# A change to a kernel

A Trainium2 kernel in Tile. Each change is traced through the code before it is run; then its result is given, and at the end why.

## The inputs

From the reference program:

~~~python
D_MODEL = 1024
BATCH = 1
SEQ = 512
DEPTH = 2
DEC_BATCH = 8
DEC_SEQ = 1
PAST_LEN = 4096
PAGE_SIZE = 128
D_INNER = D_MODEL
N_HEADS = 4
HEAD_DIM = D_INNER // N_HEADS
MCONV_W = 4
CCONV_W = 31
CHUNK = 64
N_SPLITS = 7
EPS = 1e-6
kernel_name = "hybrid_mlstm_conformer_conv_decode_step"
_first_inputs = setup_inputs
~~~

The reference program's inputs, by name, type and shape:

~~~text
x_prompt: float32 [1, 512, 1024]
x_sample: float32 [8, 1, 1024]
c_prompt: float32 [1, 1024]
c_sample: float32 [8, 1024]
state_mlstm_C: float32 [2, 8, 4, 256, 256]
state_mlstm_n: float32 [2, 8, 4, 256]
state_mlstm_m: float32 [2, 8, 4]
state_mlstm_conv: float32 [2, 8, 3, 1024]
state_conv: float32 [2, 8, 30, 1024]
w_ada: float32 [2, 1024, 3072]
b_ada: float32 [2, 3072]
norm_w: float32 [2, 1024]
w_in: float32 [2, 1024, 7168]
mconv_w: float32 [2, 4, 1024]
mconv_b: float32 [2, 1024]
w_q: float32 [2, 4, 256, 256]
w_k: float32 [2, 4, 256, 256]
w_v: float32 [2, 4, 256, 256]
w_gate: float32 [2, 3072, 8]
b_gate: float32 [2, 8]
gn_w: float32 [2, 1024]
skip: float32 [2, 1024]
w_br_m: float32 [2, 1024, 1024]
cconv_w: float32 [2, 31, 1024]
cconv_b: float32 [2, 1024]
cln_w: float32 [2, 1024]
cln_b: float32 [2, 1024]
w_br_c: float32 [2, 1024, 1024]
w_out: float32 [2, 1024, 1024]
final_norm_w: float32 [1024]
~~~

## The kernel

This version passes the check below.

~~~python
from contextlib import ExitStack
import numpy as np
import concourse.bacc as bacc
import concourse.bass as bass
import concourse.tile as tile
from concourse import mybir
from concourse.bass_utils import run_bass_kernel_spmd
from concourse.masks import make_identity
F32 = mybir.dt.float32
F32R = mybir.dt.float32r
I32 = mybir.dt.int32
AF = mybir.ActivationFunctionType
ALU = mybir.AluOpType
AX = mybir.AxisListType
PSUM = bass.MemoryType.PSUM
DRAM = bass.MemoryType.DRAM
L = 2
D = 1024
KT = D // 128
TP = 512
TS = 8
T = TP + TS
HT = T // 2
QT = T // 4
H = 4
DH = 256
V1 = DH + 1
W4 = 4
W31 = 31
S0 = 24
EPS = 1e-6
NEG = -1e30
NPAIR = 40
RAWB = 2
S8B = 3
WB = 3
T5B = 4
LOW = 1000
KO = 5
O_BADA = 0
O_NORM = 24
O_WG = 0
O_MCB = O_WG + 192
O_GN = O_MCB + 8
O_SKIP = O_GN + 8
O_CCB = O_SKIP + 8
O_CLW = O_CCB + 8
O_CLB = O_CLW + 8
O_MCW = O_CLB + 8
O_CCW = O_MCW + KT * W4
NV = O_CCW + KT * W31
PR_GAB = 0
PR_XM = 8
PR_ZM = 12
PR_GMB = 16
PR_ZC = 24
PR_GC = 28
PR_BRC = 32
PR_OUT = 36
def build(nc, tc, ctx, ap):
    def pool(name, bufs=1, **kw):
        return ctx.enter_context(tc.tile_pool(name=name, bufs=bufs, **kw))
    const = pool("const")
    big = pool("big")
    wts = pool("wts")
    s8 = pool("s8")
    tmp = pool("tmp")
    sml = pool("sml")
    psp = pool("psp", space=PSUM)
    dr = pool("dr", space=DRAM)
    v, s, g, te = nc.vector, nc.scalar, nc.gpsimd, nc.tensor
    ident = const.tile([128, 128], F32, name="ident")
    make_identity(nc, ident)
    sel32 = const.tile([128, 32], F32, name="sel32")
    selt = tmp.tile([128, 32], F32, tag="t520", bufs=T5B, name="selt")
    v.tensor_tensor(out=sel32, in0=ident[:, 0:32], in1=ident[:, 32:64], op=ALU.add)
    v.tensor_tensor(out=selt, in0=ident[:, 64:96], in1=ident[:, 96:128], op=ALU.add)
    v.tensor_tensor(out=sel32, in0=sel32, in1=selt, op=ALU.add)
    unused = const.tile([128, 1], F32, name="unused")
    v.tensor_reduce(out=unused, in_=sel32[:, 0:S0], op=ALU.add, axis=AX.X)
    ones = const.tile([128, 128], F32, name="ones")
    v.memset(ones, 1.0)
    selg = const.tile([128, 48], F32, name="selg")
    v.memset(selg, 0.0)
    v.tensor_copy(selg[:, 0:16].rearrange("p (i h) -> p i h", i=4),
                  sel32[:, 0:4].unsqueeze(1).to_broadcast([128, 4, 4]))
    v.tensor_copy(selg[:, 32:48].rearrange("p (i h) -> p i h", i=4),
                  sel32[:, 4:8].unsqueeze(1).to_broadcast([128, 4, 4]))
    selr = const.tile([48, 16], F32R, name="selr")
    v.memset(selr.bitcast(F32), 0.0)
    s.copy(selr[0:16], ident[0:16, 0:16])
    s.copy(selr[32:48], ident[0:16, 0:16])
    identr = const.tile([128, 128], F32R, name="identr")
    s.copy(identr, ident)
    mneg0 = tmp.tile([128, 128], F32, tag="t520", bufs=T5B, name="mneg0")
    g.memset(mneg0, 0.0)
    g.affine_select(out=mneg0, in_=mneg0, pattern=[[1, 128]], compare_op=ALU.is_ge,
                    fill=NEG, base=0, channel_multiplier=-1)
    mneg = const.tile([128, 128], F32R, name="mneg")
    s.copy(mneg, mneg0)
    mk = const.tile([16, TP], F32, name="mk")
    g.memset(mk, 1.0)
    mkv = mk.rearrange("p (b c) -> p b c", b=4)
    g.affine_select(out=mkv, in_=mkv, pattern=[[4, 4], [0, 128]], compare_op=ALU.is_gt,
                    fill=0.0, base=4, channel_multiplier=-1)
    fnw = const.tile([128, KT], F32, name="fnw")
    nc.sync.dma_start(fnw, ap["fnw"])
    zq = const.tile([128, KT * TS * TS + 32], F32, name="zq")
    v.memset(zq, 0.0)
    ur = const.tile([48, TP], F32R, name="ur")
    v.memset(ur.bitcast(F32), 0.0)
    vtok = const.tile([128, V1], F32, name="vtok")
    v.memset(vtok, 1.0)
    def pm(name, tag="m", bufs=3):
        return psp.tile([128, 512], F32, tag=tag, bufs=bufs, name=name)
    HALF = (slice(0, HT), slice(HT, T))
    def t520(name):
        return tmp.tile([128, T], F32, tag="t520", bufs=T5B, name=name)
    def rsqrt(vv, shape, tag):
        yi = sml.tile(shape, I32, tag="yi" + tag, bufs=1, name="yi")
        t = sml.tile(shape, F32, tag="yt" + tag, bufs=1, name="yt")
        y = yi.bitcast(F32)
        v.tensor_scalar(out=yi, in0=vv.bitcast(I32), scalar1=-0.5, scalar2=1597463007.0,
                        op0=ALU.mult, op1=ALU.add)
        for _ in range(3):
            v.tensor_tensor(out=t, in0=y, in1=y, op=ALU.mult)
            v.scalar_tensor_tensor(out=t, in0=t, scalar=-0.5, in1=vv, op0=ALU.mult, op1=ALU.mult)
            v.scalar_tensor_tensor(out=y, in0=t, scalar=1.5, in1=y, op0=ALU.add, op1=ALU.mult)
        return y
    def split_w(src, n, w=1024):
        out = []
        for i in range(n):
            sl = wts.tile([128, w], F32, tag="raw", bufs=RAWB, name="raw")
            nc.sync.dma_start(sl, src[:, i * w:(i + 1) * w])
            hi = wts.tile([128, w], F32R, tag="whi", bufs=WB, name="whi")
            lo = wts.tile([128, w], F32R, tag="wlo", bufs=WB, name="wlo")
            s.copy(hi, sl)
            g.tensor_tensor(out=lo, in0=sl, in1=hi.bitcast(F32), op=ALU.subtract)
            out.append((hi, lo))
        return out
    def dense(w, xh, xl, nk, evac):
        hi, lo = w
        for c in range(2):
            p = pm("pd", "d")
            n = 0
            for k in range(nk):
                ws = slice(k * 128, (k + 1) * 128)
                for a, b in ((hi, xh), (hi, xl), (lo, xh)):
                    mm = te.matmul(p[:, 0:HT], a[:, ws], b[:, k, HALF[c]], start=(n == 0), stop=(n == 3 * nk - 1))
                    n += 1
            evac(HALF[c], p[:, 0:HT])
        return mm
    def col_sums(acc, src, first, last):
        for j in range(4):
            te.matmul(acc[32 * j:32 * j + 32, 0:QT], ones[:, 0:32], src[:, j * QT:(j + 1) * QT],
                      start=first, stop=last)
    def col_bcast(src, name):
        ps = []
        for c in range(2):
            p = pm(name)
            for j in range(2):
                te.matmul(p[:, j * QT:(j + 1) * QT],
                          ident[:, 64 * c + 32 * j:64 * c + 32 * j + 1].to_broadcast([128, 128]), src,
                          start=True, stop=True)
            ps.append(p[:, 0:HT])
        return ps
    def sum_sq(x):
        acc = pm("rms")
        for k in range(KT):
            sq = t520("sq")
            s.activation(sq, x[:, k, :], AF.Square)
            col_sums(acc, sq, k == 0, k == KT - 1)
        return acc
    def rstd_of(acc):
        var = sml.tile([128, QT], F32, tag="var", bufs=1, name="var")
        v.tensor_scalar(out=var, in0=acc[:, 0:QT], scalar1=1.0 / D, scalar2=EPS, op0=ALU.mult, op1=ALU.add)
        return rsqrt(var, [128, QT], "q")
    cT = const.tile([128, KT, 32], F32, name="cT")
    v.memset(cT, 0.0)
    cin = tmp.tile([128, KT, 9], F32, tag="t520", bufs=T5B, name="cin")
    nc.sync.dma_start(cin, ap["cT"])
    s.activation(cT[:, :, 0:9], cin, AF.Silu)
    def dense_pair(w0, w1, xh, xl, evac0, evac1, hook):
        accs = []
        for i, w in enumerate((w0, w1)):
            for c in range(2):
                p = pm("pd", "d") if i == 0 else pm("pd", "cv", 2)
                accs.append((w, c, p, (evac0, evac1)[i]))
        def step(acc, k):
            (hi, lo), c, p, _ = acc
            ws = slice(k * 128, (k + 1) * 128)
            for i, (a, b) in enumerate(((hi, xh), (hi, xl), (lo, xh))):
                te.matmul(p[:, 0:HT], a[:, ws], b[:, k, HALF[c]], start=(k == 0 and i == 0),
                          stop=(k == KT - 1 and i == 2))
        for k in range(KO):
            for acc in accs:
                step(acc, k)
            hook(k)
        for acc in accs:
            for k in range(KO, KT):
                step(acc, k)
            acc[3](HALF[acc[1]], acc[2][:, 0:HT])
    def ada_start(l):
        avec = sml.tile([128, 32], F32, tag="avec", bufs=2, name="avec")
        nc.sync.dma_start(avec, ap["avec"][l])
        mod = sml.tile([128, 24, 9], F32, tag="mod", bufs=2, name="mod")
        sa = sml.tile([128, KT, 9], F32, tag="sa", bufs=2, name="sa")
        return avec, mod, sa
    def ada_load(l, c, tag):
        raw = big.tile([128, 4, 2, 512], F32, tag=tag, name="wada")
        for kp in range(0, 4, 2):
            nc.sync.dma_start(raw[:, kp:kp + 2], ap["w_ada"][l, c, kp:kp + 2].rearrange("a p k c -> p a k c"))
        return raw
    def ada_chunk(l, adas, c, tag, ps=("m", 3)):
        return ada_mul(adas, c, ada_load(l, c, tag), ps)
    def ada_mul(adas, c, raw, ps=("m", 3)):
        vec, mod, sa = adas
        acc = pm("ada", *ps)
        for k in range(KT):
            r = 32 * (k % 4)
            te.matmul(acc[r:r + 32, :], cT[:, k, :], raw[:, k // 2, k % 2, :], start=(k < 4), stop=(k >= 4))
        asb = t520("asb")
        s.copy(asb[:, 0:512], acc)
        def tail():
            pt = pm("adat", *ps)
            ks = slice(c * 4, c * 4 + 4)
            for i in range(4):
                te.matmul(pt[:, i * 9:i * 9 + 9], asb[:, i * 128:(i + 1) * 128], sel32[:, 0:9], start=True, stop=True)
            v.tensor_tensor(out=mod[:, ks, :], in0=pt[:, 0:36].rearrange("p (m r) -> p m r", r=9),
                            in1=vec[:, O_BADA + c * 4:O_BADA + c * 4 + 4].unsqueeze(2).to_broadcast([128, 4, 9]),
                            op=ALU.add)
            if c in (2, 3):
                o = (c - 2) * 4
                v.scalar_tensor_tensor(out=sa[:, o:o + 4, :], in0=mod[:, ks, :], scalar=1.0,
                                       in1=vec[:, O_NORM + o:O_NORM + o + 4].unsqueeze(2).to_broadcast([128, 4, 9]),
                                       op0=ALU.add, op1=ALU.mult)
        return tail
    def pcol(vec, o, k):
        return vec[:, o + k:o + k + 1]
    def split_act(hi, lo, src, eng=None):
        s.copy(hi, src)
        (eng or v).tensor_tensor(out=lo, in0=src, in1=hi.bitcast(F32), op=ALU.subtract)
    x = big.tile([128, KT, T], F32, tag="xc", name="x")
    for k in range(0, KT, 2):
        nc.sync.dma_start(x[:, k:k + 2], ap["x"][:, k:k + 2])
    acc = sum_sq(x)
    x_src = ap["x"]
    adas = ada_start(0)
    for l in range(L):
        avec, mod, sa = adas
        if l == 0:
            raws = [ada_load(l, 2, "q"), ada_load(l, 0, "v")]
        w01 = split_w(ap["wst"][l, PR_GAB], 2)
        rb = col_bcast(rstd_of(acc), "rb")
        if l == 0:
            raws += [ada_load(l, 3, "k"), ada_load(l, 1, "q")]
            for k in range(KT):
                for c in range(2):
                    v.tensor_tensor(out=x[:, k, HALF[c]], in0=x[:, k, HALF[c]], in1=rb[c], op=ALU.mult)
            for i in range(2):
                ada_mul(adas, 2 - 2 * i, raws[i], ("d", 3))()
        hh = big.tile([128, KT, T], F32R, tag="hh", name="hh")
        hl = big.tile([128, KT, T], F32R, tag="hl", name="hl")
        def norm_in(k):
            t = t520("hx")
            if l == 0:
                s.activation(hh[:, k, 0:TP], x[:, k, 0:TP], AF.Identity, scale=sa[:, k, 0:1], bias=mod[:, k, 0:1])
                v.tensor_scalar(out=t[:, 0:TP], in0=x[:, k, 0:TP], scalar1=sa[:, k, 0:1], scalar2=mod[:, k, 0:1],
                                op0=ALU.mult, op1=ALU.add)
                v.tensor_tensor(out=hl[:, k, 0:TP], in0=t[:, 0:TP], in1=hh.bitcast(F32)[:, k, 0:TP], op=ALU.subtract)
            else:
                for c in range(2):
                    v.scalar_tensor_tensor(out=t[:, HALF[c]], in0=x[:, k, HALF[c]], scalar=sa[:, k, 0:1], in1=rb[c],
                                           op0=ALU.mult, op1=ALU.mult)
                s.activation(hh[:, k, 0:TP], t[:, 0:TP], AF.Identity, bias=mod[:, k, 0:1])
                v.scalar_tensor_tensor(out=hl[:, k, 0:TP], in0=t[:, 0:TP], scalar=mod[:, k, 0:1],
                                       in1=hh.bitcast(F32)[:, k, 0:TP], op0=ALU.add, op1=ALU.subtract)
            if k % 4 == 0:
                ks = slice(k, k + 4)
                hs = sml.tile([128, 4, TS], F32, tag="hs", bufs=2, name="hs")
                v.tensor_tensor(out=hs, in0=x[:, ks, TP:T], in1=sa[:, ks, 1:9], op=ALU.mult)
                if l:
                    v.tensor_tensor(out=hs, in0=hs, in1=rb[1][:, HT - TS:HT].unsqueeze(1).to_broadcast([128, 4, TS]),
                                    op=ALU.mult)
                v.tensor_tensor(out=hs, in0=hs, in1=mod[:, ks, 1:9], op=ALU.add)
                split_act(hh[:, ks, TP:T], hl[:, ks, TP:T], hs)
        def hook(k):
            if l == 0 and k == 1:
                raws.append(ada_mul(adas, 3, raws[2], ("d", 3)))
            if l == 0 and k == 3:
                raws.pop()()
                ada_mul(adas, 1, raws[3])()
                for k in range(4, KT):
                    norm_in(k)
        for k in range(KT if l else 4):
            norm_in(k)
        filler = []
        def fill(n):
            with tc.high_priority(offset=-LOW):
                for _ in range(min(n, len(filler))):
                    filler.pop(0)()
        vec = sml.tile([128, NV], F32, tag="vec", bufs=1, name="vec")
        nc.sync.dma_start(vec, ap["vec"][l])
        rows = sml.tile([48, 9], F32, tag="rows", bufs=1, name="rows")
        nc.sync.dma_start(rows, ap["rows"][l])
        u = None
        utail = sml.tile([128, KT, W31 - 1], F32, tag="utail", name="utail")
        def conv31_sample(k):
            us = sml.tile([128, W31, TS], F32, tag="us", bufs=2, name="us")
            nc.sync.dma_start(us[:, 0:W31 - 1], ap["conv"][l, k])
            v.tensor_copy(us[:, W31 - 1], u[:, k, TP:T])
            nc.sync.dma_start(ap["o_conv_s"][l, k], us[:, 1:W31])
            pr = tmp.tile([128, W31, TS], F32, tag="t520", bufs=T5B, name="upr")
            cw = vec[:, O_CCW + k * W31:O_CCW + (k + 1) * W31]
            v.tensor_tensor(out=pr, in0=us, in1=cw.unsqueeze(2).to_broadcast([128, W31, TS]), op=ALU.mult)
            v.tensor_reduce(out=u[:, k, TP:T], in_=pr.rearrange("p w b -> p b w"), op=ALU.add, axis=AX.X)
            v.tensor_scalar(out=u[:, k, TP:T], in0=u[:, k, TP:T], scalar1=pcol(vec, O_CCB, k), scalar2=None,
                            op0=ALU.add)
        def conv31_tasks(k):
            acc = []
            def wcol(sft):
                o = O_CCW + k * W31 + W31 - 1 - sft
                return vec[:, o:o + 1]
            def first():
                acc.extend(psp.tile([128, TP], F32, tag="cv", bufs=2, name="cv") for _ in range(2))
                v.tensor_scalar(out=acc[0], in0=u[:, k, 0:TP], scalar1=wcol(0), scalar2=pcol(vec, O_CCB, k),
                                op0=ALU.mult, op1=ALU.add)
            def second():
                v.memset(acc[1][:, 0:2], 0.0)
                v.tensor_scalar(out=acc[1][:, 2:TP], in0=u[:, k, 0:TP - 2], scalar1=wcol(2), scalar2=None,
                                op0=ALU.mult)
            def tap(a, sft):
                v.scalar_tensor_tensor(out=acc[a][:, sft:TP], in0=u[:, k, 0:TP - sft], scalar=wcol(sft),
                                       in1=acc[a][:, sft:TP], op0=ALU.mult, op1=ALU.add)
            def last():
                o = t520("co")
                v.scalar_tensor_tensor(out=o[:, 1:TP], in0=u[:, k, 0:TP - 1], scalar=wcol(1),
                                       in1=acc[1][:, 1:TP], op0=ALU.mult, op1=ALU.add)
                v.tensor_copy(u[:, k, 0:1], acc[0][:, 0:1])
                v.tensor_tensor(out=u[:, k, 1:TP], in0=acc[0][:, 1:TP], in1=o[:, 1:TP], op=ALU.add)
            return [first, second] + [lambda sft=sft: tap(1 - sft % 2, sft) for sft in range(3, W31)] + [last]
        def gab(k, raw=False, w=None):
            wb, wa = w or split_w(ap["wst"][l, PR_GAB + k], 2)
            sg = t520("sg")
            def evb(c, p):
                if raw:
                    s.copy(sg[:, c], p)
                else:
                    s.activation(sg[:, c], p, AF.Sigmoid)
            def eva(c, p):
                v.tensor_tensor(out=u[:, k, c], in0=p, in1=sg[:, c], op=ALU.mult)
            mm = None
            if w:
                dense_pair(wb, wa, hh, hl, evb, eva, hook)
            else:
                dense(wb, hh, hl, KT, evb)
                if raw:
                    s.activation(sg, sg, AF.Sigmoid)
                mm = dense(wa, hh, hl, KT, eva)
            g.tensor_copy(utail[:, k, :], u[:, k, TP - W31 + 1:TP])
            conv31_sample(k)
            filler.extend(conv31_tasks(k))
            if k == KT - 1:
                nc.sync.dma_start(ap["o_conv_p"][l], utail)
            return mm
        mtail = sml.tile([128, KT, W4 - 1], F32, tag="mtail", name="mtail")
        def proj(w, src, dst, h, sc):
            for m in range(2):
                wm = tuple(a[:, m * 256:(m + 1) * 256] for a in w)
                if sc is None:
                    dense(wm, src[:, 0], src[:, 1], 2, lambda c, p: s.copy(dst[:, 2 * h + m, c], p))
                else:
                    dense(wm, src[:, 0], src[:, 1], 2,
                          lambda c, p: s.activation(dst[:, 2 * h + m, c], p, AF.Copy, scale=sc))
        def do_xm(h):
            ws = split_w(ap["wst"][l, PR_XM + h], 2)
            xm = s8.tile([128, 2, T], F32, tag="s4", bufs=2, name="xm")
            xms = s8.tile([128, 2, 2, T], F32R, tag="s8", bufs=S8B, name="xms")
            acs = sml.tile([128, 2, TS], F32, tag="acs", bufs=2, name="acs")
            for j in range(2):
                k = 2 * h + j
                def ev(c, p):
                    s.copy(xm[:, j, c], p)
                    s.copy(xms[:, 0, j, c], p)
                dense(ws[j], hh, hl, KT, ev)
                v.tensor_tensor(out=xms[:, 1, j], in0=xm[:, j], in1=xms.bitcast(F32)[:, 0, j], op=ALU.subtract)
                g.tensor_copy(mtail[:, k, :], xm[:, j, TP - W4 + 1:TP])
                cw = O_MCW + k * W4
                ac = pm("ac")
                s.activation(ac, xm[:, j, 0:TP], AF.Copy, scale=vec[:, cw + 3:cw + 4])
                for sft in range(1, W4):
                    v.scalar_tensor_tensor(out=ac[:, sft:TP], in0=xm[:, j, 0:TP - sft],
                                           scalar=vec[:, cw + 3 - sft:cw + 4 - sft], in1=ac[:, sft:TP],
                                           op0=ALU.mult, op1=ALU.add)
                s.activation(xc[:, k, 0:TP], ac, AF.Silu, bias=pcol(vec, O_MCB, k))
            xw = sml.tile([128, 2, W4, TS], F32, tag="xw", bufs=2, name="xw")
            nc.sync.dma_start(xw[:, :, 0:W4 - 1], ap["mconv"][l, h])
            v.tensor_copy(xw[:, :, W4 - 1], xm[:, :, TP:T])
            nc.sync.dma_start(ap["o_mconv_s"][l, h], xw[:, :, 1:W4])
            xp = sml.tile([128, 2, W4, TS], F32, tag="xp", bufs=2, name="xp")
            cw = vec[:, O_MCW + 2 * h * W4:O_MCW + (2 * h + 2) * W4].rearrange("p (j w) -> p j w", j=2)
            v.tensor_tensor(out=xp, in0=xw, in1=cw.unsqueeze(3).to_broadcast([128, 2, W4, TS]), op=ALU.mult)
            v.tensor_reduce(out=acs, in_=xp.rearrange("p j w b -> p j b w"), op=ALU.add, axis=AX.X)
            for j in range(2):
                s.activation(xc[:, 2 * h + j, TP:T], acs[:, j], AF.Silu, bias=pcol(vec, O_MCB, 2 * h + j))
            return xms
        def do_v(h, xms):
            proj(split_w(ap["wqkv"][l, h][:, 1024:1536], 1, 512)[0], xms, vv, h, None)
        def do_qk(h):
            w = split_w(ap["wqkv"][l, h][:, 0:1024], 1)[0]
            xcs = s8.tile([128, 2, 2, T], F32R, tag="s8", bufs=S8B, name="xcs")
            for j in range(2):
                k = 2 * h + j
                s.copy(xcs[:, 0, j], xc[:, k, :])
                v.tensor_tensor(out=xcs[:, 1, j], in0=xc[:, k, :], in1=xcs.bitcast(F32)[:, 0, j], op=ALU.subtract)
                g.tensor_scalar(out=xc[:, k, :], in0=xc[:, k, :], scalar1=pcol(vec, O_SKIP, k), scalar2=1.0,
                                op0=ALU.mult, op1=ALU.mult)
            proj(tuple(a[:, 0:512] for a in w), xcs, q, h, None)
            proj(tuple(a[:, 512:1024] for a in w), xcs, kk, h, DH ** -0.5)
        u = big.tile([128, KT, T], F32, tag="u", name="u")
        gab(0, w=w01)
        if l == 0:
            gtails = [ada_chunk(l, adas, 4, "v"), ada_chunk(l, adas, 5, "k")]
        for tail in gtails:
            tail()
        xc = big.tile([128, KT, T], F32, tag="xc", name="xc")
        q = big.tile([128, KT, T], F32, tag="q", name="q")
        kk = big.tile([128, KT, T], F32, tag="k", name="kk")
        vv = big.tile([128, KT, T], F32, tag="v", name="vv")
        xms = {0: do_xm(0)}
        for h in range(H):
            if h + 1 < H:
                xms[h + 1] = do_xm(h + 1)
            else:
                gab(1)
            fill(10)
            do_v(h, xms.pop(h))
            do_qk(h)
            fill(8)
        nc.sync.dma_start(ap["o_mconv_p"][l], mtail)
        gsb = t520("gsb")
        g4 = s8.tile([48, 4, T], F32, tag="s8", bufs=S8B, name="g4")
        gif, ge, gw, logf = (g4[:, i, :] for i in range(4))
        sxt = s8.tile([48, 2 * T], F32, tag="s4", bufs=2, name="sxt")
        st = sxt[:, 0:TP]
        v.memset(st[0:32], 0.0)
        xe = sxt[0:4, T:T + 384].rearrange("p (a b c) -> p a b c", a=3, b=4)
        v.memset(xe, 0.0)
        srcs = [(t, k) for t in range(3) for k in range(KT)]
        for c in HALF:
            pg = pm("pg")
            for r in range(6):
                for j in range(4):
                    t, k = srcs[r * 4 + j]
                    o = O_WG + (t * 8 + k) * 8
                    te.matmul(pg[32 * j:32 * j + 32, 0:HT], vec[:, o:o + 32], (q, kk, vv)[t][:, k, c],
                              start=(r == 0), stop=(r == 5))
            s.copy(gsb[:, c], pg[:, 0:HT])
            pf = pm("pf")
            te.matmul(pf[0:48, 0:HT], selg, gsb[:, c], start=True, stop=True)
            s.activation(gif[0:48, c], pf[0:48, 0:HT], AF.Identity, bias=rows[:, 0:1])
        s.activation(ge[32:48], gif[32:48], AF.Abs)
        s.activation(ge[32:48], ge[32:48], AF.Exp, scale=-1.0)
        v.tensor_scalar(out=gw[32:48], in0=ge[32:48], scalar1=1.0, scalar2=None, op0=ALU.add)
        v.scalar_tensor_tensor(out=ge[32:48], in0=gw[32:48], scalar=-1.0, in1=ge[32:48],
                               op0=ALU.add, op1=ALU.subtract)
        s.activation(gw[32:48], gw[32:48], AF.Ln)
        v.tensor_tensor(out=gw[32:48], in0=gw[32:48], in1=ge[32:48], op=ALU.subtract)
        v.scalar_tensor_tensor(out=logf[0:16], in0=gif[32:48], scalar=0.0, in1=gw[32:48],
                               op0=ALU.min, op1=ALU.subtract)
        gi = gif[0:16]
        lf = logf[0:16]
        gF = gw[0:16, 0:TP]
        gm = ge[0:16, 0:TP]
        v.tensor_tensor_scan(out=gF, data0=mk, data1=lf[:, 0:TP], initial=0.0, op0=ALU.mult, op1=ALU.add)
        v.tensor_tensor_scan(out=gm, data0=lf[:, 0:TP], data1=gi[:, 0:TP], initial=0.0, op0=ALU.add, op1=ALU.max)
        nc.sync.dma_start(ap["o_m_p"][l], gm[0:4, TP - 1:TP])
        v.tensor_tensor(out=st[0:16], in0=gi[:, 0:TP], in1=gF, op=ALU.subtract)
        v.tensor_copy(st[32:48], gm)
        v.tensor_tensor(out=gF, in0=gF, in1=gm, op=ALU.subtract)
        v.tensor_copy(ur[0:16], gF)
        v.tensor_tensor(out=ur[32:48], in0=gF, in1=ur.bitcast(F32)[0:16], op=ALU.subtract)
        lms = sml.tile([16, TS], F32, name="lms")
        mn = sml.tile([16, TS], F32, name="mn")
        v.tensor_tensor(out=lms, in0=lf[:, TP:T], in1=rows[0:16, 1:9], op=ALU.add)
        v.tensor_tensor(out=mn, in0=lms, in1=gi[:, TP:T], op=ALU.max)
        nc.sync.dma_start(ap["o_m_s"][l], mn[0:4])
        sx = sml.tile([16, 3, TS], F32, name="sx")
        v.tensor_tensor(out=sx[:, 0], in0=lms, in1=mn, op=ALU.subtract)
        v.tensor_tensor(out=sx[:, 1], in0=gi[:, TP:T], in1=mn, op=ALU.subtract)
        v.tensor_scalar(out=sx[:, 2], in0=mn, scalar1=-1.0, scalar2=None, op0=ALU.mult)
        s.activation(sx, sx, AF.Exp)
        for hh_ in range(4):
            v.tensor_scalar(out=xe[:, :, hh_, S0:32], in0=sx[0:4], scalar1=ident[0:4, hh_:hh_ + 1],
                            scalar2=None, op0=ALU.mult)
        mm = gab(2, raw=True)
        pt = pm("pst")
        with tc.issue_after(mm.ins):
            for b in range(4):
                te.transpose(pt[:, b * 48:(b + 1) * 48], st[:, b * 128:(b + 1) * 128], ident[0:48, 0:48])
        stT = sml.tile([128, 4, 48], F32, name="stT")
        v.tensor_copy(stT, pt[:, 0:192].rearrange("p (b r) -> p b r", b=4))
        en = sml.tile([128, 4, 4], F32, name="en")
        s.activation(en, stT[:, :, 32:36], AF.Exp, scale=-1.0)
        psc = pm("psc")
        te.matmul(psc[:, 0:256], ones[0:4, :], xe[:, 0:2].rearrange("p a b c -> p (a b c)"), start=True, stop=True)
        for i in range(3):
            te.matmul(psc[:, 256 + 2 * i:258 + 2 * i], xe[:, i].rearrange("p b c -> p (b c)"), ones[0:4, 0:2],
                      start=True, stop=True)
        bc = sml.tile([128, 2, 4, TS], F32, name="bc")
        v.tensor_copy(bc, psc[:, 0:256].rearrange("p (a h c) -> p a h c", a=2, h=4)[:, :, :, S0:32])
        sp = sml.tile([128, 3], F32, name="sp")
        v.tensor_copy(sp, psc[:, 256:262].rearrange("p (a r) -> p a r", r=2)[:, :, 0])
        v.tensor_tensor(out=sp[:, 2:3], in0=sp[:, 2:3], in1=unused, op=ALU.add)
        pv_ = pm("pvt")
        for j in range(2):
            for h in range(H):
                te.matmul(pv_[32 * h:32 * h + 32, j * 128:(j + 1) * 128], vv[:, 2 * h + j, T - 32:T], ident,
                          start=True, stop=True)
        prod = tmp.tile([128, KT, 32], F32, tag="t520", bufs=T5B, name="prod")
        v.tensor_tensor(out=prod, in0=q[:, :, T - 32:T], in1=kk[:, :, T - 32:T], op=ALU.mult)
        for j in range(2):
            for h in range(H):
                te.matmul(pv_[32 * h:32 * h + 32, 256:258], prod[:, 2 * h + j, :], ones[:, 0:2],
                          start=(j == 0), stop=(j == 1))
        v.tensor_copy(vtok[:, 0:DH], pv_[:, 0:DH])
        qk = sml.tile([128, 1], F32, name="qk")
        v.tensor_copy(qk, pv_[:, 256:257])
        vsc = dr.tile([TS, H, V1], F32, name="vsc", tag="vsc", bufs=2)
        for h in range(H):
            nc.sync.dma_start(vsc[:, h, :], vtok[32 * h + S0:32 * h + 32, :])
        zz = zq[:, S0:S0 + KT * TS * TS].rearrange("p (k b c) -> p k b c", k=KT, b=TS)
        zdiag = bass.AP(zz.tensor, zz.offset, [zz.ap[0], [TS * TS, KT], [TS + 1, TS]])
        v.tensor_copy(zdiag, q[:, :, TP:T])
        wsk = sml.tile([128, H, 2, TS], F32, name="wsk")
        v.tensor_tensor(out=wsk, in0=kk[:, :, TP:T].rearrange("p (h j) b -> p h j b", h=H),
                        in1=bc[:, 1].unsqueeze(2).to_broadcast([128, H, 2, TS]), op=ALU.mult)
        qc = sml.tile([128, V1], F32, name="qc")
        def sample(b):
            cb = s8.tile([128, KT, V1], F32, tag="s8", bufs=S8B, name="cb")
            nc.sync.dma_start(cb, ap["C0"][l, b])
            vb = s8.tile([128, H, V1], F32, tag="s4", bufs=2, name="vb")
            nc.sync.dma_start(vb.rearrange("p h c -> p (h c)"),
                              vsc[b].rearrange("h c -> (h c)").partition_broadcast(128))
            p = pm("pqc")
            for j in range(2):
                for h in range(H):
                    k = 2 * h + j
                    o = (k * TS + b) * TS
                    te.matmul(p[32 * h:32 * h + 32, 0:V1], zq[:, o:o + 32], cb[:, k, :],
                              start=(j == 0), stop=(j == 1))
            if b == 0:
                v.tensor_copy(qc, p[:, 0:V1])
            else:
                v.tensor_tensor(out=qc, in0=qc, in1=p[:, 0:V1], op=ALU.add)
            for h in range(H):
                s.activation(cb[:, 2 * h:2 * h + 2, :], cb[:, 2 * h:2 * h + 2, :], AF.Copy,
                             scale=bc[:, 0, h, b:b + 1])
                for j in range(2):
                    v.scalar_tensor_tensor(out=cb[:, 2 * h + j, :], in0=vb[:, h, :], scalar=wsk[:, h, j, b:b + 1],
                                           in1=cb[:, 2 * h + j, :], op0=ALU.mult, op1=ALU.add)
            nc.sync.dma_start(ap["o_C_s"][l, b], cb)
        NG = 4 * H + 1
        hvs = [kk[:, 2 * h:2 * h + 2, :].rearrange("p a c -> p (a c)")[:, 0:4 * V1].rearrange(
            "p (a c) -> p a c", a=4) for h in range(H)]
        mv = sml.tile([128, NG, 2], F32, name="mv")
        dn = sml.tile([128, NG], F32, name="dn")
        scl = sml.tile([128, 2, NG], F32, name="scl")
        def stats(o, src, enx):
            n = src.shape[1]
            for a in range(n):
                bs = sml.tile([128, 6], F32, tag="bst", bufs=2, name="bst")
                v.bn_stats(bs, src[:, a, 0:DH])
                v.bn_aggr(mv[:, o + a], bs)
            den = src[:, :, DH]
            v.scalar_tensor_tensor(out=dn[:, o:o + n], in0=den, scalar=-1.0, in1=enx, op0=ALU.mult, op1=ALU.max)
            v.tensor_tensor(out=dn[:, o:o + n], in0=dn[:, o:o + n], in1=den, op=ALU.max)
        def norm_scales():
            v.tensor_scalar(out=dn, in0=dn, scalar1=1e21, scalar2=EPS ** 0.5, op0=ALU.min, op1=ALU.mult)
            v.tensor_tensor(out=dn, in0=dn, in1=dn, op=ALU.mult)
            v.tensor_tensor(out=dn, in0=dn, in1=mv[:, :, 1], op=ALU.add)
            y = rsqrt(dn, [128, NG], "g")
            v.tensor_copy(scl[:, 0], y)
            v.scalar_tensor_tensor(out=scl[:, 1], in0=mv[:, :, 0], scalar=-1.0, in1=y, op0=ALU.mult, op1=ALU.mult)
        def normalise(o, src):
            for a in range(src.shape[1]):
                g.tensor_scalar(out=src[:, a, 0:DH], in0=src[:, a, 0:DH], scalar1=scl[:, 0, o + a:o + a + 1],
                                scalar2=scl[:, 1, o + a:o + a + 1], op0=ALU.mult, op1=ALU.add)
        NB = [TP - 128 * i for i in range(4)]
        OB = [0, 512, 896, 1152]
        def mlstm(h):
            v1 = tmp.tile([128, 4, V1], F32, tag="v1", bufs=1, name="v1")
            g.memset(v1[:, :, DH:V1], 1.0)
            P = tmp.tile([128, 1280], F32, tag="P", bufs=1, name="P")
            ws = sml.tile([128, 4], F32, tag="wsl", bufs=2, name="wsl")
            for i in range(4):
                n, t0 = NB[i], 128 * i
                pu = pm("pu")
                p = pm("pds")
                r = 4 * i + h
                te.matmul(pu[:, 0:n], selr[:, r:r + 1].to_broadcast([48, 128]), ur[:, t0:TP],
                          start=True, stop=False)
                te.matmul(pu[:, 0:128], identr, mneg, start=False, stop=True)
                for j in range(2):
                    te.matmul(p[:, 0:n], kk[:, 2 * h + j, t0:t0 + 128], q[:, 2 * h + j, t0:TP],
                              start=(j == 0), stop=(j == 1))
                dd = t520("dd")
                s.activation(dd[:, 0:n], pu[:, 0:n], AF.Exp, bias=stT[:, i, r:r + 1])
                v.tensor_tensor(out=P[:, OB[i]:OB[i] + n], in0=dd[:, 0:n], in1=p[:, 0:n], op=ALU.mult)
                v.tensor_copy(ws[:, i:i + 1], dd[:, n - 1:n])
            def tok_major(src, a):
                p = pm("ptok")
                for b in range(2):
                    for j in range(2):
                        o = (b * 2 + j) * 128
                        t0 = (2 * a + b) * 128
                        te.transpose(p[:, o:o + 128], src[:, 2 * h + j, t0:t0 + 128], ident)
                return p
            for a in range(2):
                p = tok_major(vv, a)
                s.copy(v1[:, 2 * a:2 * a + 2, 0:DH], p.rearrange("p (b c) -> p b c", b=2))
            kw = []
            for a in range(2):
                p = tok_major(kk, a)
                kt = tmp.tile([128, 2, DH], F32, tag="t520", bufs=T5B, name="kw")
                for b in range(2):
                    s.activation(kt[:, b, :], p[:, b * 256:(b + 1) * 256], AF.Copy,
                                 scale=ws[:, 2 * a + b:2 * a + b + 1])
                    kw.append(kt[:, b, :])
            hv = hvs[h]
            for lb in range(4):
                p = pm("ppv")
                for i in range(lb + 1):
                    o = OB[i] + (lb - i) * 128
                    te.matmul(p[:, 0:V1], P[:, o:o + 128], v1[:, i, :], start=(i == 0), stop=(i == lb))
                s.copy(hv[:, lb], p[:, 0:V1])
            for j in range(2):
                p = pm("pcf")
                for i in range(4):
                    te.matmul(p[:, 0:V1], kw[i][:, j * 128:(j + 1) * 128], v1[:, i, :],
                              start=(i == 0), stop=(i == 3))
                cf = tmp.tile([128, V1], F32, tag="t520", bufs=T5B, name="cf")
                s.copy(cf, p[:, 0:V1])
                nc.sync.dma_start(ap["o_C_p"][l, h, :, j], cf)
            stats(4 * h, hv, en[:, :, h])
        def mlstm_out(h):
            hv = hvs[h]
            for j in range(2):
                pt = pm("pth")
                for a in range(4):
                    te.transpose(pt[:, a * 128:(a + 1) * 128], hv[:, a, j * 128:(j + 1) * 128], ident)
                xs = xc[:, 2 * h + j, 0:TP]
                v.scalar_tensor_tensor(out=xs, in0=pt, scalar=pcol(vec, O_GN, 2 * h + j), in1=xs,
                                       op0=ALU.mult, op1=ALU.add)
        for h in range(H):
            mlstm(h)
            sample(2 * h)
            sample(2 * h + 1)
            if h:
                gab(h + 2)
            fill(16)
        s1 = sml.tile([128, 1], F32, name="s1")
        v.tensor_tensor(out=s1, in0=sp[:, 1:2], in1=qk, op=ALU.mult)
        nt = tmp.tile([128, V1], F32, tag="t520", bufs=T5B, name="nt")
        v.tensor_scalar(out=nt, in0=vtok, scalar1=s1, scalar2=None, op0=ALU.mult)
        v.scalar_tensor_tensor(out=nt, in0=qc, scalar=sp[:, 0:1], in1=nt, op0=ALU.mult, op1=ALU.add)
        hn = nt.unsqueeze(1)
        stats(4 * H, hn, sp[:, 2:3])
        norm_scales()
        normalise(4 * H, hn)
        pt = pm("pths")
        for j in range(2):
            te.transpose(pt[:, j * 128:(j + 1) * 128], hn[:, 0, j * 128:(j + 1) * 128], ident)
        hsm = sml.tile([128, H, 2, TS], F32, name="hsm")
        for j in range(2):
            v.tensor_tensor(
                out=hsm[:, :, j, :],
                in0=pt[:, j * 128:(j + 1) * 128].rearrange("p (h c) -> p h c", h=H)[:, :, S0:32],
                in1=vec[:, O_GN:O_GN + 8].rearrange("p (h j) -> p h j", j=2)[:, :, j:j + 1].to_broadcast(
                    [128, H, TS]), op=ALU.mult)
        v.tensor_tensor(out=xc[:, :, TP:T], in0=xc[:, :, TP:T], in1=hsm.rearrange("p h j b -> p (h j) b"),
                        op=ALU.add)
        gab(6)
        for h in range(H):
            normalise(4 * h, hvs[h])
        for h in range(H):
            mlstm_out(h)
        gab(7)
        hmh = big.tile([128, KT, T], F32R, tag="q", name="hmh")
        hml = big.tile([128, KT, T], F32R, tag="k", name="hml")
        for m0 in range(0, KT, 2):
            ws = split_w(ap["wst"][l, PR_ZM + m0 // 2], 2)
            for j in range(2):
                m = m0 + j
                sz = t520("sz")
                dense(ws[j], hh, hl, KT, lambda c, p: s.activation(sz[:, c], p, AF.Silu))
                v.tensor_tensor(out=xc[:, m, :], in0=xc[:, m, :], in1=sz, op=ALU.mult)
                split_act(hmh[:, m, :], hml[:, m, :], xc[:, m, :])
                fill(10)
        def layer_norm():
            acc = pm("lnm")
            for k in range(KT):
                col_sums(acc, u[:, k, :], k == 0, k == KT - 1)
            mean = sml.tile([128, QT], F32, tag="mean", bufs=1, name="mean")
            v.tensor_scalar(out=mean, in0=acc[:, 0:QT], scalar1=1.0 / D, scalar2=None, op0=ALU.mult)
            mb = col_bcast(mean, "mb")
            acc = pm("lnv")
            for k in range(KT):
                for c in range(2):
                    v.tensor_tensor(out=u[:, k, HALF[c]], in0=u[:, k, HALF[c]], in1=mb[c], op=ALU.subtract)
                sq = t520("lsq")
                s.activation(sq, u[:, k, :], AF.Square)
                col_sums(acc, sq, k == 0, k == KT - 1)
            rb = col_bcast(rstd_of(acc), "lrb")
            for k in range(KT):
                for c in range(2):
                    v.scalar_tensor_tensor(out=u[:, k, HALF[c]], in0=u[:, k, HALF[c]], scalar=pcol(vec, O_CLW, k),
                                           in1=rb[c], op0=ALU.mult, op1=ALU.mult)
                s.activation(u[:, k, :], u[:, k, :], AF.Silu, bias=pcol(vec, O_CLB, k))
        mrg = big.tile([128, KT, T], F32, tag="v", name="mrg")
        for m in range(KT):
            wg, wb = split_w(ap["wst"][l, PR_GMB + m], 2)
            sg = t520("sgm")
            dense(wg, hh, hl, KT, lambda c, p: s.activation(sg[:, c], p, AF.Sigmoid))
            dense(wb, hmh, hml, KT,
                  lambda c, p: v.tensor_tensor(out=mrg[:, m, c], in0=p, in1=sg[:, c], op=ALU.mult))
            fill(16)
        sgc = big.tile([128, KT, T], F32, tag="k", name="sgc")
        for m0 in range(0, KT, 2):
            ws = split_w(ap["wst"][l, PR_GC + m0 // 2], 2)
            for j in range(2):
                mm = dense(ws[j], hh, hl, KT, lambda c, p: s.activation(sgc[:, m0 + j, c], p, AF.Sigmoid))
            fill(16)
            if m0 == 2:
                fill(1000)
                with tc.issue_after(mm.ins):
                    layer_norm()
        zh = big.tile([128, KT, T], F32R, tag="xc", name="zh")
        zl = big.tile([128, KT, T], F32R, tag="q", name="zl")
        for m0 in range(0, KT, 2):
            ws = split_w(ap["wst"][l, PR_ZC + m0 // 2], 2)
            for j in range(2):
                m = m0 + j
                sz = t520("szc")
                dense(ws[j], hh, hl, KT, lambda c, p: s.activation(sz[:, c], p, AF.Silu))
                v.tensor_tensor(out=u[:, m, :], in0=u[:, m, :], in1=sz, op=ALU.mult)
                split_act(zh[:, m, :], zl[:, m, :], u[:, m, :])
        mh = big.tile([128, KT, T], F32R, tag="hh", name="mh")
        ml = big.tile([128, KT, T], F32R, tag="hl", name="ml")
        for m0 in range(0, KT, 2):
            ws = split_w(ap["wst"][l, PR_BRC + m0 // 2], 2)
            for j in range(2):
                m = m0 + j
                t = t520("yc")
                dense(ws[j], zh, zl, KT,
                      lambda c, p: v.tensor_tensor(out=t[:, c], in0=p, in1=sgc[:, m, c], op=ALU.mult))
                v.tensor_tensor(out=mrg[:, m, :], in0=mrg[:, m, :], in1=t, op=ALU.add)
                split_act(mh[:, m, :], ml[:, m, :], mrg[:, m, :])
        x = big.tile([128, KT, T], F32, tag="xc", name="xr")
        if l + 1 < L:
            xd = dr.tile([128, KT, T], F32, name="xd")
            adas = ada_start(l + 1)
        acc = pm("rmsn")
        for m0 in range(0, KT, 2):
            ws = split_w(ap["wst"][l, PR_OUT + m0 // 2], 2)
            for j in range(2):
                m = m0 + j
                xo = t520("xo")
                nc.sync.dma_start(xo, x_src[:, m, :])
                gate = mod[:, 16 + m, 0:1]
                ts_ = sml.tile([128, TS], F32, tag="ots", bufs=2, name="ots")
                def ev(c, p):
                    n = HT if c is HALF[0] else HT - TS
                    v.scalar_tensor_tensor(out=x[:, m, c.start:c.start + n], in0=p[:, 0:n], scalar=gate,
                                           in1=xo[:, c.start:c.start + n], op0=ALU.mult, op1=ALU.add)
                    if n < HT:
                        v.tensor_tensor(out=ts_, in0=p[:, n:HT], in1=mod[:, 16 + m, 1:9], op=ALU.mult)
                        v.tensor_tensor(out=x[:, m, TP:T], in0=ts_, in1=xo[:, TP:T], op=ALU.add)
                dense(ws[j], mh, ml, KT, ev)
                if l + 1 < L:
                    nc.sync.dma_start(xd[:, m, :], x[:, m, :])
                sq = t520("sqo")
                s.activation(sq, x[:, m, :], AF.Square)
                col_sums(acc, sq, m == 0, m == KT - 1)
            if l + 1 < L and m0 in (4, 6):
                tail()
            if l + 1 < L and m0 in (2, 4):
                tail = ada_chunk(l + 1, adas, *((2, "q"), (3, "v"))[m0 // 4])
        if l + 1 < L:
            tails = [ada_chunk(l + 1, adas, 0, "k"), ada_chunk(l + 1, adas, 1, "u")]
            for tail in tails:
                tail()
            gtails = [ada_chunk(l + 1, adas, 4, "q"), ada_chunk(l + 1, adas, 5, "v")]
            x_src = xd
    rb = col_bcast(rstd_of(acc), "frb")
    for k in range(KT):
        for c in range(2):
            v.scalar_tensor_tensor(out=x[:, k, HALF[c]], in0=x[:, k, HALF[c]], scalar=fnw[:, k:k + 1], in1=rb[c],
                                   op0=ALU.mult, op1=ALU.mult)
        nc.sync.dma_start(ap["o_y"][:, k, :], x[:, k, :])
OUTS = {
    "o_y": (128, KT, T),
    "o_C_p": (L, H, 128, 2, V1),
    "o_m_p": (L, H, 1),
    "o_mconv_p": (L, 128, KT, W4 - 1),
    "o_conv_p": (L, 128, KT, W31 - 1),
    "o_C_s": (L, TS, 128, KT, V1),
    "o_m_s": (L, H, TS),
    "o_mconv_s": (L, H, 128, 2, W4 - 1, TS),
    "o_conv_s": (L, KT, 128, W31 - 1, TS),
}
def lay_out(i):
    i = {k: np.asarray(a) for k, a in i.items()}
    c = np.ascontiguousarray
    def feat(a):
        return c(np.moveaxis(a.reshape(a.shape[:-1] + (KT, 128)), -1, 0))
    def vecs(a):
        return np.moveaxis(a.reshape(L, -1, 128), 2, 1)
    def blocks(w):
        n = w.shape[2] // 128
        return np.transpose(w.reshape(L, KT, 128, n, 128), (0, 3, 2, 1, 4)).reshape(L, n, 128, 1024)
    x = np.concatenate([i["x_prompt"][0], i["x_sample"][:, 0]], axis=0)
    cc = np.concatenate([i["c_prompt"], i["c_sample"]], axis=0)
    win = blocks(i["w_in"])
    xm, zm, ga, gb, zc, gm, gc = [win[:, 8 * n:8 * n + 8] for n in range(7)]
    brm, brc, out = (blocks(i[n]) for n in ("w_br_m", "w_br_c", "w_out"))
    def inter(a, b):
        return np.stack([a, b], axis=2).reshape(L, 16, 128, 1024)
    st = np.concatenate([inter(gb, ga), xm, zm, inter(gm, brm), zc, gc, brc, out], axis=1)
    st = np.transpose(st.reshape(L, NPAIR, 2, 128, 1024), (0, 1, 3, 2, 4)).reshape(L, NPAIR, 128, 2048)
    wqkv = np.stack([i["w_q"], i["w_k"], i["w_v"]], axis=2)
    wqkv = wqkv.reshape(L, H, 3, 2, 128, 2, 128)
    wqkv = np.transpose(wqkv, (0, 1, 4, 2, 5, 3, 6)).reshape(L, H, 128, 1536)
    w_ada = i["w_ada"].reshape(L, 4, 2, 128, 6, 512)
    w_ada = np.transpose(w_ada, (0, 4, 1, 3, 2, 5))
    wg = np.transpose(i["w_gate"].reshape(L, 24, 128, 8), (0, 2, 1, 3)).reshape(L, 128, 192)
    def taps(a, w):
        return np.transpose(a.reshape(L, w, KT, 128), (0, 3, 2, 1)).reshape(L, 128, KT * w)
    avec = np.concatenate([vecs(i["b_ada"]), vecs(i["norm_w"])], axis=2)
    vec = np.concatenate([wg, vecs(i["mconv_b"]), vecs(i["gn_w"]),
                          vecs(i["skip"]), vecs(i["cconv_b"]), vecs(i["cln_w"]), vecs(i["cln_b"]),
                          taps(i["mconv_w"], W4), taps(i["cconv_w"], W31)], axis=2)
    rows = np.zeros((L, 48, 9), np.float32)
    rows[:, 0:16, 0] = np.tile(i["b_gate"][:, 0:4], (1, 4))
    rows[:, 32:48, 0] = np.tile(i["b_gate"][:, 4:8], (1, 4))
    rows[:, 0:16, 1:9] = np.tile(np.swapaxes(i["state_mlstm_m"], 1, 2), (1, 4, 1))
    C0 = np.concatenate([i["state_mlstm_C"], i["state_mlstm_n"][..., None]], axis=-1)
    C0 = np.transpose(C0.reshape(L, TS, H, 2, 128, V1), (0, 1, 4, 2, 3, 5)).reshape(L, TS, 128, KT, V1)
    conv = np.transpose(i["state_conv"].reshape(L, TS, W31 - 1, KT, 128), (0, 3, 4, 2, 1))
    mconv = np.transpose(i["state_mlstm_conv"].reshape(L, TS, W4 - 1, H, 2, 128), (0, 3, 5, 4, 2, 1))
    r = {"x": np.moveaxis(feat(x), 1, 2), "cT": np.moveaxis(feat(cc), 1, 2),
         "w_ada": w_ada, "vec": vec, "avec": avec, "rows": rows, "fnw": np.ascontiguousarray(i["final_norm_w"].reshape(KT, 128).T),
         "wst": st, "wqkv": wqkv, "C0": C0, "conv": conv, "mconv": mconv}
    return {k: c(a) for k, a in r.items()}
def take_out(r):
    y = np.transpose(r["o_y"], (2, 1, 0)).reshape(T, D)
    cp = np.swapaxes(r["o_C_p"], 2, 3).reshape(L, 1, H, DH, V1)
    cs = np.transpose(r["o_C_s"].reshape(L, TS, 128, H, 2, V1), (0, 1, 3, 4, 2, 5)).reshape(L, TS, H, DH, V1)
    mcp = np.transpose(r["o_mconv_p"], (0, 3, 2, 1)).reshape(L, 1, W4 - 1, D)
    ccp = np.transpose(r["o_conv_p"], (0, 3, 2, 1)).reshape(L, 1, W31 - 1, D)
    mcs = np.transpose(r["o_mconv_s"], (0, 5, 4, 1, 3, 2)).reshape(L, TS, W4 - 1, D)
    ccs = np.transpose(r["o_conv_s"], (0, 4, 3, 1, 2)).reshape(L, TS, W31 - 1, D)
    outs = (y[None, 0:TP], y[TP:T, None],
            cp[..., 0:DH], cp[..., DH], r["o_m_p"].reshape(L, 1, H), mcp, ccp,
            cs[..., 0:DH], cs[..., DH], np.swapaxes(r["o_m_s"], 1, 2), mcs, ccs)
    return tuple(np.ascontiguousarray(o) for o in outs)
def kernel(**inputs):
    arrays = lay_out(inputs)
    nc = bacc.Bacc("TRN2", target_bir_lowering=False, num_devices=1, dynamic_dma_scratch_size=1024)
    ap = {n: nc.dram_tensor(n, a.shape, mybir.dt.from_np(a.dtype), kind="ExternalInput").ap()
          for n, a in arrays.items()}
    for n, shape in OUTS.items():
        ap[n] = nc.dram_tensor(n, shape, F32, kind="ExternalOutput").ap()
    with tile.TileContext(nc, schedule_with_timeline_sim=True) as tc, ExitStack() as ctx:
        build(nc, tc, ctx, ap)
    r = run_bass_kernel_spmd(nc, [arrays], core_ids=[0])
    return take_out(r.results[0])
~~~

## The check

Each version is built for the chip and then run in the instruction-level simulator with its race detector on. The run must end, and the outputs must be finite and agree with the reference within bounds. A version can fail by a data race, a semaphore race, a deadlock, NaN or inf, wrong values, a read of memory that it has not written, or a refusal by the build. The simulator fills memory that was never written with NaN and refuses most reads of bytes that still belong to an earlier tile. Tile gives a tile its slot at its first write; tiles of one tag take their slots in the order in which the code first writes them, while other ready work may be reordered; a deadlock over slots is found when the kernel is built.

## Change 1, to the kernel above

~~~diff
--- before.py
+++ after.py
@@ -206,10 +206,14 @@
         mod = sml.tile([128, 24, 9], F32, tag="mod", bufs=2, name="mod")
         sa = sml.tile([128, KT, 9], F32, tag="sa", bufs=2, name="sa")
         return avec, mod, sa
+    def ada_tile(tag):
+        return big.tile([128, 4, 2, 512], F32, tag=tag, name="wada")
+    def ada_half(l, c, raw, kp):
+        nc.sync.dma_start(raw[:, kp:kp + 2], ap["w_ada"][l, c, kp:kp + 2].rearrange("a p k c -> p a k c"))
     def ada_load(l, c, tag):
-        raw = big.tile([128, 4, 2, 512], F32, tag=tag, name="wada")
+        raw = ada_tile(tag)
         for kp in range(0, 4, 2):
-            nc.sync.dma_start(raw[:, kp:kp + 2], ap["w_ada"][l, c, kp:kp + 2].rearrange("a p k c -> p a k c"))
+            ada_half(l, c, raw, kp)
         return raw
     def ada_chunk(l, adas, c, tag, ps=("m", 3)):
         return ada_mul(adas, c, ada_load(l, c, tag), ps)
@@ -421,6 +425,8 @@
         gab(0, w=w01)
         if l == 0:
             gtails = [ada_chunk(l, adas, 4, "v"), ada_chunk(l, adas, 5, "k")]
+        else:
+            gtails.append(ada_mul(adas, *raws.pop(0)))
         for tail in gtails:
             tail()
         xc = big.tile([128, KT, T], F32, tag="xc", name="xc")
@@ -760,6 +766,7 @@
         if l + 1 < L:
             xd = dr.tile([128, KT, T], F32, name="xd")
             adas = ada_start(l + 1)
+            raws = [(2, ada_load(l + 1, 2, "u"))]
         acc = pm("rmsn")
         for m0 in range(0, KT, 2):
             ws = split_w(ap["wst"][l, PR_OUT + m0 // 2], 2)
@@ -776,21 +783,25 @@
                     if n < HT:
                         v.tensor_tensor(out=ts_, in0=p[:, n:HT], in1=mod[:, 16 + m, 1:9], op=ALU.mult)
                         v.tensor_tensor(out=x[:, m, TP:T], in0=ts_, in1=xo[:, TP:T], op=ALU.add)
-                dense(ws[j], mh, ml, KT, ev)
+                mm = dense(ws[j], mh, ml, KT, ev)
                 if l + 1 < L:
+                    if m % 2 == 0:
+                        raws.append(((3, 0, 1, 4)[m // 2], ada_tile("qkvu"[m // 2])))
+                    with tc.issue_after(mm.ins):
+                        ada_half(l + 1, *raws[-1], m % 2 * 2)
                     nc.sync.dma_start(xd[:, m, :], x[:, m, :])
                 sq = t520("sqo")
                 s.activation(sq, x[:, m, :], AF.Square)
                 col_sums(acc, sq, m == 0, m == KT - 1)
-            if l + 1 < L and m0 in (4, 6):
+            if l + 1 < L and m0 in (2, 4):
                 tail()
-            if l + 1 < L and m0 in (2, 4):
-                tail = ada_chunk(l + 1, adas, *((2, "q"), (3, "v"))[m0 // 4])
+            if l + 1 < L and m0 < 4:
+                tail = ada_mul(adas, *raws.pop(0))
         if l + 1 < L:
-            tails = [ada_chunk(l + 1, adas, 0, "k"), ada_chunk(l + 1, adas, 1, "u")]
-            for tail in tails:
+            for tail in [ada_mul(adas, *raws.pop(0)) for _ in range(2)]:
                 tail()
-            gtails = [ada_chunk(l + 1, adas, 4, "q"), ada_chunk(l + 1, adas, 5, "v")]
+            raws.append((5, ada_load(l + 1, 5, "q")))
+            gtails = [ada_mul(adas, *raws.pop(0))]
             x_src = xd
     rb = col_bcast(rstd_of(acc), "frb")
     for k in range(KT):
~~~

### Trace

1. The hunks in order.
 - `ada_load` is split into `ada_tile(tag)`, which requests a `big` tile, and `ada_half(l, c, raw, kp)`, which does one 2-row DMA on `nc.sync`.
 - After `gab(0, w=w01)` in layer 1, `gtails.append(ada_mul(adas, *raws.pop(0)))`. This touches PSUM tag `m` and SBUF tag `t520`.
 - Before the output loop, `raws = [(2, ada_load(l + 1, 2, "u"))]`, in `big` tag `u`.
 - In the output loop, `mm = dense(...)`; each even m requests a tile of tag `"qkvu"[m // 2]` for chunk `(3, 0, 1, 4)[m // 2]`; each m loads a half under `tc.issue_after(mm.ins)`.
 - Tails run at m0 = 2, 4; `ada_mul` runs after m0 = 0, 2.
 - After the loop: two `ada_mul`s with their tails, a load of chunk 5 into `q`, and `gtails` from one more `ada_mul`.

2. The split load. `ada_half` takes (l, c, raw, kp) and copies `w_ada[l, c, kp:kp + 2]` into `raw[:, kp:kp + 2]`. `ada_load` calls it with kp 0 and 2, so all four rows are written as before. The output loop calls `ada_half(l + 1, *raws[-1], m % 2 * 2)`: kp = 0 for even m, 2 for odd m. Could a pop come between an even m and the next odd m and shift `raws[-1]`? The pop stands after the `for j` loop, so both halves go to one tile.

3. The list by hand at l = 0. Start: [2u].
 - m = 0 appends (3, q) and loads rows 0:2; m = 1 loads rows 2:4. No tail at m0 = 0; pop gives 2u, multiplied. List [3q].
 - m0 = 2: m = 2 appends (0, k). `tail()` finishes chunk 2. Pop gives 3q. List [0k].
 - m0 = 4: appends (1, v). `tail()` finishes chunk 3. No pop. List [0k, 1v].
 - m0 = 6: appends (4, u). No tail, no pop. List [0k, 1v, 4u].
 - After the loop two pops give 0 and 1, both tails run; list [4u]. Then (5, q) is appended, and the pop gives 4. List [5q].
 - Layer 1 pops 5 after `gab(0)`. Chunks 2, 3, 0, 1, 4, 5 are each loaded in full and multiplied once. The row halves that `raw[:, k // 2, k % 2, :]` reads are all written earlier in code.

4. Consumers of the chunk results. In layer 1 `norm_in` reads `sa` (written by chunks 2 and 3) and `mod` 0 to 7 (chunks 0 and 1). Those four tails all run inside layer 0's code, before layer 1 starts. `mod` 16 to 23 (chunks 4 and 5) is read by `gate` and `ots` in layer 1's output loop, while `for tail in gtails` runs right after `gab(0)`. Does the appended tail join the right list? `gtails` was rebound at the end of layer 0 to the one tail of chunk 4, and the append makes it two. At l = 0 the other branch builds its own list. Inside layer 0's loop `mod` in `ev` is the layer-0 tile unpacked at the top, because `adas` is rebound without unpacking; `mod`, `sa` and `avec` have two slots each. Order closes this.

5. Single-slot `big` tags. Does any new first write precede the last read of the former owner?
 - u: former owner last read in `split_act(zh..., u)` of the ZC loop, before the output loop. Chunk 2 then owns it; its matmuls are coded after m0 = 0, while chunk 4's first DMA is at m = 6. Layer 1's `u` is first written in `gab(0)`, after chunk 4's matmuls in code.
 - q: `zl` last read in the BRC loop; chunk 3 from m = 0, its multiply after m0 = 2; chunk 5 loaded after the loop; layer 1's `q` is first written in `do_qk(0)`, after chunk 5's multiply.
 - k: `sgc` last read in BRC; chunk 0 consumed after the loop; next `kk` in `do_qk`.
 - v: `mrg` last read in BRC; chunk 1 consumed after the loop; next `vv` in `do_v`.
 Every owner's readers precede the next owner's first write in code, so a slot wait always points backwards. Tile generates the waits, both DMA halves included. Tile size is 4 × 2 × 512 = 4096 words against KT × T = 4160, so no tag grows.

6. `issue_after` around a DMA. The block draws edges only from instructions on the engine of `mm.ins`, which is TensorE; `ada_half` issues on SP, so it may add no edge at all. Is correctness resting on that edge? It is not: data order comes from the tile's own dependencies. If an edge were drawn it would point to the matmul just coded, with no cycle. `dense` returns its last matmul, so `mm` is never None here.

7. PSUM tag `m`, three slots. `rmsn` is held from m = 0 to layer 1's `rstd_of`. With it, `ada` is released by `s.copy(asb...)`, and `adat` by the tail's vector ops: at most three. At the loop end two `ada` accumulators come one after the other, each freed by its own copy. In layer 1 two `rb` tiles follow; all their readers are in `norm_in`, before `gab(0)`, whose matmuls use `d` and `cv`. The later `ada_mul(5)` therefore waits only on earlier work. The memory page of the Trainium skill says a start clears has_written over a bank and the quadrants written; each `acc[r:r + 32]` group starts once per quadrant, and that code is untouched.

8. Tag `t520`, four slots. A held `asb` now spans m0 = 0 to 2 and 2 to 4, beside `xo` and `sqo`. In m0 = 2 the sequence is `xo`, `sqo`, `xo`, `sqo` with one slot held, leaving three; each `xo` frees after `ev`, each `sqo` after `col_sums`. None needs the tail. After the loop two `asb` are held, then freed; chunk 4's stays through layer 1's `norm_in` and `gab(0)`. There the temporaries `hx`, `sg` and `upr` cycle through three slots, and each is released by work coded before the tail. Chunk 5's `asb` is first written after them, then two are held with two slots free. The tails need only PSUM and the two-slot tags `mod` and `sa`, so no circular wait over slots appears.

9. Names and the last layer. At l = 0 `raws` holds bare tiles, used by `hook` by index and finished in `gab(0)`; the rebinding to pairs comes in the output section. In layer 1 `hook` touches nothing, since its branches test `l == 0`. At l = 1 every new output-loop line is under `l + 1 < L`, except `mm = dense(...)`, harmless. The list ends empty.

10. Weighing. No fault was met in slots, halves, chunk order or release order. The riskiest new access is chunk 4's load into `u` at m = 6 while chunk 2 held that slot; the pop of chunk 2 after m0 = 0 places all its readers earlier. The next is chunk 5's raw tile in `q` across the layer boundary, closed by its multiply standing before `do_qk(0)`. The forecast is that the version passes.

Verdict before the run: it passes the check (chance of passing: 91 in 100).

### Result

The version passed the check.

## Why change 1 passed

A near version read memory that it had not written, or went out of bounds:

~~~text
RuntimeError: Attempt to read data for sbuf tensor sa_6746 (id: 521) accessed memory that's uninitialized
~~~

From that version to this one:

~~~diff
--- before.py
+++ after.py
@@ -794,8 +794,8 @@
                 s.activation(sq, x[:, m, :], AF.Square)
                 col_sums(acc, sq, m == 0, m == KT - 1)
+            if l + 1 < L and m0 in (2, 4):
+                tail()
             if l + 1 < L and m0 < 4:
                 tail = ada_mul(adas, *raws.pop(0))
-            if l + 1 < L and 0 < m0 < 6:
-                tail()
         if l + 1 < L:
             for tail in [ada_mul(adas, *raws.pop(0)) for _ in range(2)]:
~~~

The place most easily broken is the name `tail`. It holds one pending closure, and only calling it writes `mod` and `sa` for that chunk. In the passing order, `if l + 1 < L and m0 in (2, 4):` with `tail()` stands before `tail = ada_mul(adas, *raws.pop(0))`. After m0 = 0 the name holds chunk 2; at m0 = 2 chunk 2's tail runs, then the name is rebound to chunk 3; at m0 = 4 chunk 3's tail runs. Both halves of `sa` are written before layer 1's `norm_in` reads `sa[:, k, 0:1]`.

The near version rebinds first. At m0 = 2, `ada_mul` for chunk 3 replaces chunk 2's closure before anything called it, then `if l + 1 < L and 0 < m0 < 6:` runs chunk 3's tail; at m0 = 4 it runs again. Chunk 2's tail never runs, so `sa[:, 0:4]` and `mod` 8 to 11 stay unwritten. Layer 1's `norm_in` at k = 0 then reads unwritten `sa`, which fits the message naming `sa_6746`; that this is the exact read is likely, since the message names only the tensor. The rule is from the code: a deferred Python closure writes nothing until called. The message supplies the unwritten read.

The trace in hindsight. The deciding step is 3, which runs the list in code order: at m0 = 2 "`tail()` finishes chunk 2. Pop gives 3q", so chunk 2's closure is called before the rebinding. Step 4 then ties chunks 2 and 3 to `sa`, the tensor the near version left unwritten. Step 10 names the load into `u` as the riskiest access and does not mention the rebinding of `tail`, though step 3 had closed it. Recounted: chunks 2, 3, 0, 1, 4, 5 are each multiplied once; 4096 words fit 4160. The pass settles the slot doubts of steps 5, 7 and 8, which are found when the kernel is built; the simulator run proves nothing about the chip.

To carry over. When a change re-times deferred closures kept in one rebindable name, run the loop trip by trip and check that each closure is called exactly once before the name is rebound, and that its outputs are written before their first reader.
